# Deeper output ring over all eight PSUM banks, an earlier low-part split for the first mix chunk, and a reordered two-tile GEMM

A Trainium2 kernel in raw Bass, reviewed for correctness before it was run.

## The reference

~~~python
import math
import jax, jax.numpy as jnp
from jax import lax
import numpy as np
D_MODEL = 1024
BATCH = 1
SEQ = 1024
DEPTH = 2
DEC_BATCH = 8
DEC_SEQ = 8
PAST_LEN = 4096
PAGE_SIZE = 128
HEAD_DIM = 64
GMLP_HEADS = 8
GMLP_WIDTH = GMLP_HEADS * HEAD_DIM
CHUNK = 128
ATTN_HEADS = 8
KV_HEADS = 2
GQA_GROUP = ATTN_HEADS // KV_HEADS
ATTN_WIDTH = ATTN_HEADS * HEAD_DIM
KV_WIDTH = KV_HEADS * HEAD_DIM
WINDOW = 128
ROPE_THETA = 10000.0
MIX_WIDTH = GMLP_WIDTH + ATTN_WIDTH
IN_WIDTH = 2 * GMLP_WIDTH + ATTN_WIDTH + 2 * KV_WIDTH
D_FF = 2816
CONV_WIDTH = 3
LN_EPS = 1e-5
DEEPNORM_ALPHA = (2.0 * DEPTH) ** 0.25
DEEPNORM_BETA = (8.0 * DEPTH) ** -0.25
NEG_INF = -1e30
kernel_name = "hybrid_gmlp_swa_sink_convffn_deepnorm_step"
def layer_norm(x, g, b):
    xf = x.astype(jnp.float32)
    mu = jnp.mean(xf, axis=-1, keepdims=True)
    var = jnp.mean(jnp.square(xf - mu), axis=-1, keepdims=True)
    y = (xf - mu) * lax.rsqrt(var + LN_EPS)
    return (y * g.astype(jnp.float32) + b.astype(jnp.float32)).astype(x.dtype)
def rotary(x, pos):
    half = HEAD_DIM // 2
    inv_freq = ROPE_THETA ** (-jnp.arange(half, dtype=jnp.float32) / half)
    ang = pos.astype(jnp.float32)[:, None] * inv_freq[None, :]
    cos = jnp.cos(ang)[:, None, :]
    sin = jnp.sin(ang)[:, None, :]
    xf = x.astype(jnp.float32)
    x1, x2 = xf[..., :half], xf[..., half:]
    out = jnp.concatenate([x1 * cos - x2 * sin, x2 * cos + x1 * sin], axis=-1)
    return out.astype(x.dtype)
def chunk_spatial(v, w_s, b_s):
    L = v.shape[-3]
    wm = jnp.where(jnp.tril(jnp.ones((L, L), dtype=bool)), w_s, 0.0)
    return jnp.einsum('hts,...shc->...thc', wm.astype(v.dtype), v) + b_s.T[:, :, None].astype(v.dtype)
def sink_attention(q, k, v, q_pos, k_pos, sinks):
    scale = HEAD_DIM ** -0.5
    s = jnp.einsum('...qhgd,...shd->...hgqs', q, k).astype(jnp.float32) * scale
    diff = q_pos[..., :, None] - k_pos[..., None, :]
    mask = (diff >= 0) & (diff < WINDOW) & (k_pos[..., None, :] >= 0)
    s = jnp.where(mask[..., None, None, :, :], s, NEG_INF)
    sink = sinks.astype(jnp.float32).reshape(KV_HEADS, GQA_GROUP)[:, :, None, None]
    m = jnp.maximum(jnp.max(s, axis=-1, keepdims=True), sink)
    p = jnp.exp(s - m)
    denom = jnp.sum(p, axis=-1, keepdims=True) + jnp.exp(sink - m)
    p = (p / denom).astype(v.dtype)
    return jnp.einsum('...hgqs,...shd->...qhgd', p, v).astype(q.dtype)
def trunk_layer(x, pos, is_prompt, swa_k_prev, swa_v_prev, conv_prev,
                w_in, gmlp_ln_g, gmlp_ln_b, w_spatial, b_spatial, attn_sinks, w_out,
                ln1_g, ln1_b, w_up, conv_w, conv_b, w_down, ln2_g, ln2_b):
    Bn, T, _ = x.shape
    h = jnp.einsum('btd,de->bte', x, w_in)
    o1 = GMLP_WIDTH
    o2 = o1 + GMLP_WIDTH
    o3 = o2 + ATTN_WIDTH
    o4 = o3 + KV_WIDTH
    z_u = jax.nn.gelu(h[..., :o1], approximate=False).reshape(Bn, T, GMLP_HEADS, HEAD_DIM)
    z_v = jax.nn.gelu(h[..., o1:o2], approximate=False).reshape(Bn, T, GMLP_HEADS, HEAD_DIM)
    z_v = layer_norm(z_v, gmlp_ln_g, gmlp_ln_b)
    q = rotary(h[..., o2:o3].reshape(Bn, T, ATTN_HEADS, HEAD_DIM), pos)
    k = rotary(h[..., o3:o4].reshape(Bn, T, KV_HEADS, HEAD_DIM), pos)
    v = h[..., o4:].reshape(Bn, T, KV_HEADS, HEAD_DIM)
    if is_prompt:
        nc = T // CHUNK
        f = chunk_spatial(z_v.reshape(Bn, nc, CHUNK, GMLP_HEADS, HEAD_DIM), w_spatial, b_spatial)
        f = f.reshape(Bn, T, GMLP_HEADS, HEAD_DIM)
        nb = T // WINDOW
        qb = q.reshape(Bn, nb, WINDOW, KV_HEADS, GQA_GROUP, HEAD_DIM)
        k_cur = k.reshape(Bn, nb, WINDOW, KV_HEADS, HEAD_DIM)
        v_cur = v.reshape(Bn, nb, WINDOW, KV_HEADS, HEAD_DIM)
        k_prev = jnp.concatenate([jnp.zeros_like(k_cur[:, :1]), k_cur[:, :-1]], axis=1)
        v_prev = jnp.concatenate([jnp.zeros_like(v_cur[:, :1]), v_cur[:, :-1]], axis=1)
        k_band = jnp.concatenate([k_prev, k_cur], axis=2)
        v_band = jnp.concatenate([v_prev, v_cur], axis=2)
        start = jnp.arange(nb, dtype=jnp.int32) * WINDOW
        q_pos = start[:, None] + jnp.arange(WINDOW, dtype=jnp.int32)[None, :]
        k_pos = start[:, None] + jnp.arange(-WINDOW, WINDOW, dtype=jnp.int32)[None, :]
        attn = sink_attention(qb, k_band, v_band, q_pos, k_pos, attn_sinks)
        attn = attn.reshape(Bn, T, ATTN_HEADS, HEAD_DIM)
        new_k = k[:, -WINDOW:]
        new_v = v[:, -WINDOW:]
        conv_prefix = jnp.zeros((Bn, CONV_WIDTH - 1, 2 * D_FF), x.dtype)
    else:
        f = chunk_spatial(z_v, w_spatial[:, :T, :T], b_spatial[:, :T])
        qs = q.reshape(Bn, T, KV_HEADS, GQA_GROUP, HEAD_DIM)
        k_all = jnp.concatenate([swa_k_prev, k], axis=1)
        v_all = jnp.concatenate([swa_v_prev, v], axis=1)
        k_pos = jnp.concatenate([pos[0] - WINDOW + jnp.arange(WINDOW, dtype=jnp.int32), pos])
        attn = sink_attention(qs, k_all, v_all, pos, k_pos, attn_sinks)
        attn = attn.reshape(Bn, T, ATTN_HEADS, HEAD_DIM)
        new_k = k_all[:, -WINDOW:]
        new_v = v_all[:, -WINDOW:]
        conv_prefix = conv_prev
    gmlp_out = (z_u * f).reshape(Bn, T, GMLP_WIDTH)
    mix = jnp.concatenate([gmlp_out, attn.reshape(Bn, T, ATTN_WIDTH)], axis=-1)
    mix = jnp.einsum('bte,ed->btd', mix, w_out)
    x = layer_norm(DEEPNORM_ALPHA * x + mix, ln1_g, ln1_b)
    up = jnp.einsum('btd,df->btf', x, w_up)
    hp = jnp.concatenate([conv_prefix, up], axis=1)
    hc = conv_b + sum(conv_w[i] * hp[:, i:i + T] for i in range(CONV_WIDTH))
    new_conv = hp[:, -(CONV_WIDTH - 1):]
    g, u = hc[..., :D_FF], hc[..., D_FF:]
    y = jnp.einsum('btf,fd->btd', jax.nn.gelu(g, approximate=False) * u, w_down)
    x = layer_norm(DEEPNORM_ALPHA * x + y, ln2_g, ln2_b)
    return x, new_k, new_v, new_conv, z_v
def setup_inputs(seed: int = 0) -> dict:
    key = jax.random.key(seed)
    ks = jax.random.split(key, 24)
    def nrm(k, shape, scale):
        return jax.random.normal(k, shape, jnp.float32) * scale
    return {
        "x_prompt": nrm(ks[0], (BATCH, SEQ, D_MODEL), 1.0),
        "x_sample": nrm(ks[1], (DEC_BATCH, DEC_SEQ, D_MODEL), 1.0),
        "cache_swa_k": nrm(ks[2], (DEPTH, DEC_BATCH, WINDOW, KV_HEADS, HEAD_DIM), 1.0),
        "cache_swa_v": nrm(ks[3], (DEPTH, DEC_BATCH, WINDOW, KV_HEADS, HEAD_DIM), 1.0),
        "cache_conv": nrm(ks[4], (DEPTH, DEC_BATCH, CONV_WIDTH - 1, 2 * D_FF), 1.0),
        "w_in": nrm(ks[5], (DEPTH, D_MODEL, IN_WIDTH), D_MODEL ** -0.5),
        "gmlp_ln_g": 1.0 + nrm(ks[6], (DEPTH, GMLP_HEADS, HEAD_DIM), 0.02),
        "gmlp_ln_b": nrm(ks[7], (DEPTH, GMLP_HEADS, HEAD_DIM), 0.02),
        "w_spatial": nrm(ks[8], (DEPTH, GMLP_HEADS, CHUNK, CHUNK), 0.5 * CHUNK ** -0.5),
        "b_spatial": 1.0 + nrm(ks[9], (DEPTH, GMLP_HEADS, CHUNK), 0.02),
        "attn_sinks": nrm(ks[10], (DEPTH, ATTN_HEADS), 0.5),
        "w_out": nrm(ks[11], (DEPTH, MIX_WIDTH, D_MODEL), MIX_WIDTH ** -0.5 * DEEPNORM_BETA),
        "ln1_g": 1.0 + nrm(ks[12], (DEPTH, D_MODEL), 0.02),
        "ln1_b": nrm(ks[13], (DEPTH, D_MODEL), 0.02),
        "w_up": nrm(ks[14], (DEPTH, D_MODEL, 2 * D_FF), D_MODEL ** -0.5),
        "conv_w": nrm(ks[15], (DEPTH, CONV_WIDTH, 2 * D_FF), CONV_WIDTH ** -0.5),
        "conv_b": nrm(ks[16], (DEPTH, 2 * D_FF), 0.02),
        "w_down": nrm(ks[17], (DEPTH, D_FF, D_MODEL), D_FF ** -0.5 * DEEPNORM_BETA),
        "ln2_g": 1.0 + nrm(ks[18], (DEPTH, D_MODEL), 0.02),
        "ln2_b": nrm(ks[19], (DEPTH, D_MODEL), 0.02),
    }
def reference(x_prompt, x_sample, cache_swa_k, cache_swa_v, cache_conv,
              w_in, gmlp_ln_g, gmlp_ln_b, w_spatial, b_spatial, attn_sinks, w_out,
              ln1_g, ln1_b, w_up, conv_w, conv_b, w_down, ln2_g, ln2_b):
    pos_prompt = jnp.arange(x_prompt.shape[1], dtype=jnp.int32)
    pos_sample = PAST_LEN + jnp.arange(x_sample.shape[1], dtype=jnp.int32)
    xp, xs = x_prompt, x_sample
    kp_list, vp_list, cp_list = [], [], []
    ks_list, vs_list, cs_list, gs_list = [], [], [], []
    for l in range(DEPTH):
        weights = (w_in[l], gmlp_ln_g[l], gmlp_ln_b[l], w_spatial[l], b_spatial[l], attn_sinks[l],
                   w_out[l], ln1_g[l], ln1_b[l], w_up[l], conv_w[l], conv_b[l], w_down[l],
                   ln2_g[l], ln2_b[l])
        xp, kp, vp, cp, _ = trunk_layer(xp, pos_prompt, True, None, None, None, *weights)
        xs, kn, vn, cn, gv = trunk_layer(xs, pos_sample, False, cache_swa_k[l], cache_swa_v[l],
                                         cache_conv[l], *weights)
        kp_list.append(kp)
        vp_list.append(vp)
        cp_list.append(cp)
        ks_list.append(kn)
        vs_list.append(vn)
        cs_list.append(cn)
        gs_list.append(gv)
    new_swa_k_prompt = jnp.stack(kp_list, axis=0)
    new_swa_v_prompt = jnp.stack(vp_list, axis=0)
    new_conv_prompt = jnp.stack(cp_list, axis=0)
    new_swa_k_sample = jnp.stack(ks_list, axis=0)
    new_swa_v_sample = jnp.stack(vs_list, axis=0)
    new_conv_sample = jnp.stack(cs_list, axis=0)
    new_gmlp_v_sample = jnp.stack(gs_list, axis=0)
    return (xp, xs, new_swa_k_prompt, new_swa_v_prompt, new_conv_prompt,
            new_swa_k_sample, new_swa_v_sample, new_conv_sample, new_gmlp_v_sample)
_drawn_inputs = setup_inputs
def setup_inputs(seed=0):
    import zlib
    import numpy as np
    out = dict(_drawn_inputs(seed))
    spreads = {}
    factors = {'gmlp_ln_g': 2.733,
     'gmlp_ln_b': 2.867,
     'b_spatial': 8.0,
     'attn_sinks': 8.0,
     'conv_b': 6.132}
    for name, (base, spread) in spreads.items():
        noise = np.random.default_rng([zlib.crc32(name.encode()), seed]).standard_normal(out[name].shape)
        drawn = base * np.exp(spread * noise) if base else spread * noise
        out[name] = __import__('jax').numpy.asarray(drawn.astype(out[name].dtype))
    for name, factor in factors.items():
        out[name] = (out[name] * factor).astype(out[name].dtype)
    return out
~~~

## The kernel before

This version passed the check below.

Parts that the change does not touch are left out, as marked.

~~~python
from contextlib import ExitStack
import numpy as np
import concourse.bass as bass
from concourse import mybir
F32 = mybir.dt.float32
F32R = mybir.dt.float32r
ACT = mybir.ActivationFunctionType
ALU = mybir.AluOpType
AX = mybir.AxisListType
P = 128
D, SEQ, DEPTH, DB, DS = 1024, 1024, 2, 8, 8
HD, HEADS, KV, WINDOW, PAST = 64, 8, 2, 128, 4096
DFF = 2816
NS = DB * DS
T = SEQ + NS
KD = D // P
NB = SEQ // P
CH = [(0, 362), (362, 724), (724, T)]
CW = max(b - a for a, b in CH)
INT = 14
NZ = 10
OUTT = 3 * KD
FT = DFF // P
GR = FT // 2
UPT = 2 * FT
WT_ALL = INT + OUTT + UPT
IN0, OUT0, UP0 = 0, INT, INT + OUTT
PAIRS = WT_ALL // 2
ORDER = [0, 1, 2, 3, 4, 5, 10, 11, 12, 13, 6, 7, 8, 9]
T_ZV, T_K, T_V, T_ZU, T_Q = 0, 4, 5, 6, 10
MIX = 6
DN = 3 * KD
GD = 3 * INT + OUTT + 3 * UPT
EPS = 1e-5
ALPHA = (2.0 * DEPTH) ** 0.25
SCALE = HD ** -0.5
NEG = -1e30
XS = 4
GM_V = 10
ZC = [2, 1, 2, 1, 2, 1, 1, 0]
ZAT = [2 + sum(ZC[:b]) for b in range(NB + 1)]
LN_DVE = [(0, 0, st) for st in range(1, 7)] + [(0, 1, st) for st in range(1, 6)] \
    + [(0, 2, 1), (0, 2, 2), (0, 1, 6), (0, 2, 3), (0, 2, 4), (0, 2, 5), (0, 2, 6)] \
    + [(1, c, 2) for c in range(3)] + [(1, 0, 4), (1, 0, 5), (1, 1, 4), (1, 1, 5), (1, 0, 6), (1, 2, 4), (1, 2, 5), (1, 1, 6), (1, 2, 6)]
LN_ACT = [(0, c, st) for c in range(3) for st in range(1, 5)] \
    + [(1, c, 1) for c in range(3)] + [(1, 0, 2), (1, 0, 3), (1, 1, 2), (1, 0, 4), (1, 1, 3), (1, 2, 2), (1, 1, 4), (1, 2, 3), (1, 2, 4)]
LN_PE = [(0, c, st) for c in range(3) for st in range(1, 3)] \
    + [(1, c, st) for st in range(1, 3) for c in range(3)]
LN_SPLIT = 5
def dve_ln(l, w, c, step):
    return l * len(LN_DVE) + LN_DVE.index((w, c, step)) + 1
def act_ln(l, w, c, step):
    return l * len(LN_ACT) + LN_ACT.index((w, c, step)) + 1
def pe_ln(l, w, c, step):
    return l * len(LN_PE) + LN_PE.index((w, c, step)) + 1
def gm_at(n0, b, step):
    last = b == NB
    if step == 1:
        at = 1 if b == 0 else GM_V * (b - 1) + 5
    elif step == GM_V:
        at = GM_V * (b + 1) + (0 if last else 1)
    elif step <= 4 or last:
        at = GM_V * b + step
    else:
        at = GM_V * b + step + 1
    return n0 * GM_V + at
def out_bank(c, t):
    return (KD * c + t) % 6 if c else t % 2
def trunk(nc, x_prompt, x_sample, cache_k, cache_v, cache_conv, w_in, gmlp_g, gmlp_b, w_spatial,
          b_spatial, sinks, w_out, ln1_g, ln1_b, w_up, conv_w, conv_b, w_down, ln2_g, ln2_b,
          c_cos, c_sin, c_mask, c_smask, c_ident, c_sel,
          y_prompt, y_sample, o_kp, o_vp, o_cp, o_ks, o_vs, o_cs, o_gv):
    ctx = ExitStack()
    with ctx:
        base = 16512
        cursor = [base]
        def at(name, shape, off, dt=F32):
            return nc.alloc_sbuf_tensor_at(name, shape, dt, offset=off)
        def size(shape):
# ... lines 80 to 121 left out
        BD = at("BD", [NS, HEADS, NS], f_off + 16384)
# ... lines 123 to 147 left out
        third = size([P, KD, CW])
        mh = [at("mh0", [P, KD, CW], h_off, F32R), at("mh1", [P, KD, CW], f_off, F32R)]
        ml = [at("ml0", [P, KD, CW], h_off + third, F32R), at("ml1", [P, KD, CW], f_off + third, F32R)]
        assert 2 * third <= 6 * 4352
        sqA = at("sqA", [P, KD, CW], f_off + 2 * third)
        assert f_off + 3 * third <= end
        ah = at("ah", [P, 2, T], f_off, F32R)
        al = at("al", [P, 2, T], f_off + 8704, F32R)
        wdraw = at("wdraw", [P, D], f_off + 17408)
        wdh = at("wdh", [P, 2, D], f_off + 21504, F32R)
        wdl = at("wdl", [P, 2, D], f_off + 29696, F32R)
        assert f_off + 37888 <= end, (f_off + 37888, end)
        hg = [at(f"hg{i}", [P, T], h_off + 4352 * i) for i in range(2)]
        hu = at("hu", [P, T], h_off + 8704)
        upb = [at(f"upb{i}", [P, 2 + SEQ], h_off + 13056 + 4128 * i) for i in range(2)]
        ups = [at(f"ups{i}", [P, DB, 2 + DS], h_off + 21312 + 320 * i) for i in range(2)]
        ncv = at("ncv", [P, 4, 18], h_off + 21952)
        rowst = at("rowst", [18, 4, P], h_off + 22240)
        sqB = [at("sqB0", [P, KD, CW], h_off), at("sqB1", [P, KD, CW], f_off), at("sqB2", [P, KD, CW], f_off + third)]
        ytok = [at(f"ytok{i}", [P, D], f_off + 8192 + 4096 * i) for i in range(2)]
        mix = hT[:, MIX:MIX + KD, :]
        ps = ctx.enter_context(nc.psum_tensor("ps", [P, 8, 512], F32))
        def sem(name):
            return ctx.enter_context(nc.semaphore(name))
        S = {}
        def s(name):
            if name not in S:
                S[name] = sem(name)
            return S[name]
        for n in ("const_landed x_landed0 x_landed1 x_landed2 x_landed3 x_tr x_hi x_lo par_landed cs_landed bd_landed bd_zero par_tr "
                  "par_ev wt_tr wt_ev wt_ok w_landed0 w_landed1 w_hi w_lo gemm_done in_ev zu_ev zu_gelu gated up_ev res_ev "
                  "g_dve g_pe g_act gv_out k_sw k_rot q_sw0 q_sw1 a_pre a_sm a_max a_m a_neg a_vr a_exp a_den a_rd a_nrm "
                  "a_ptev a_oev pe_vtr pe_s pe_tr pe_pv kv_tr kv_ev kv_out kvc_landed s_pe s_dve s_act s_out c_out "
                  "m_hi m_lo ln_dve ln_act ln_pe ln_pool resid wd_landed wd_hi wd_lo conv gelu prod act_hi act_lo "
                  "rows_pe rows_ev rows_out dn_pe dn_ev y_tr y_ev0 y_ev1 y_out0 y_out1 turn pad_ok tick").split():
            s(n)
        def isreg(v):
            return not isinstance(v, int)
        def spw(sp, name, v):
            past(sp, name, v)
            if isreg(v):
                turn(sp)
        def turn(eng):
            eng.sem_inc(S["turn"], 1)
        def layers(eng, body):
            with eng.Fori(0, DEPTH) as l:
                body(l)
        rs = bass.ds
        EARLY = {n: 1 for n in ("w_lo dn_ev resid wd_lo gemm_done ln_act dn_pe g_dve kv_out pe_s pe_vtr pe_pv pe_tr "
                                "rows_pe rows_out up_ev a_ptev a_oev a_sm a_vr g_pe in_ev").split()}
        EARLY["ln_act"] = 6
        EARLY["ln_dve"] = 6
        def past(eng, name, v):
# ... lines 201 to 215 left out
        def _(sp):
            for dst, src in ((ident[:], c_ident), (mask[:], c_mask), (smask[:], c_smask), (selS[0:HEADS, :], c_sel)):
                sp.dma_start(dst, src).then_inc(S["const_landed"], 16)
            def first_pair(l):
                sp.dma_start(wraw[0][:], w_in[l, :, cols_in(0):cols_in(0) + 256].rearrange("(k p) n -> p k n", p=P))\
# ... lines 221 to 228 left out
            def body(l):
                def out_pair(l, c, m):
                    j = INT // 2 + 4 * c + m
                    load_pair(sp, l, j)
                    dst, sm, cs = wraw[j % 2], raw_sem(j), slice(256 * m, 256 * m + 256)
                    sp.dma_start(dst[:, 0:4, :], w_out[l, 0:512, cs].rearrange("(k p) n -> p k n", p=P)).then_inc(sm, 16)
                    for half in range(2):
                        sp.dma_start(dst[64 * half:64 * half + 64, 4:8, :],
                                     w_out[l, 512 + 256 * half:768 + 256 * half, cs].rearrange("(j p) n -> p j n", p=64)).then_inc(sm, 16)
                def pair_in(j):
# ... lines 239 to 241 left out
                    if c is not None:
                        sp.dma_start(dst[:], w_in[l, :, c:c + 256].rearrange("(k p) n -> p k n", p=P)).then_inc(sm, 16)
                    else:
                        q0 = 1024 + 128 * (j - 3)
# ... lines 246 to 334 left out
                def conv_rows(i):
                    spw(sp, "rows_ev", (l * GR + i + 1) * 2)
                    for n in range(2):
                        c0 = DFF * n + 256 * i
                        src = rowst[:, 2 * n:2 * n + 2, :].rearrange("r j p -> r (j p)")
                        sp.dma_start(o_cp[l, 0, :, rs(c0, 256)], src[0:2]).then_inc(S["rows_out"], 16)
                        sp.dma_start(o_cs[l, :, :, rs(c0, 256)].rearrange("b r f -> (b r) f"), src[2:18]).then_inc(S["rows_out"], 16)
                up_pair(0, 0)
                up_pair(0, 1)
# ... lines 344 to 348 left out
                    up_pair(i, 1)
                    conv_rows(i - 1)
                    down_rows(i, 0)
                    down_rows(i, 1)
                conv_rows(GR - 1)
                load_pair(sp, l + 1, 0)
                first_pair((l + 1) % DEPTH)
            layers(sp, body)
            for b in range(NB + 1):
                w = P if b < NB else NS
                past(sp, f"y_ev{b % 2}", b // 2 + 1)
                dst = y_prompt[0, b * P:(b + 1) * P, :] if b < NB else y_sample.rearrange("b t d -> (b t) d")
                sp.dma_start(dst, ytok[b % 2][0:w, :]).then_inc(S[f"y_out{b % 2}"], 16)
            past(sp, "y_out0", 16 * (NB // 2 + 1))
            past(sp, "y_out1", 16 * (NB // 2))
            past(sp, "gv_out", 16 * DEPTH)
            past(sp, "kv_out", 32 * DEPTH)
            past(sp, "c_out", 32 * DEPTH)
            past(sp, "s_out", 256 * DEPTH)
            past(sp, "rows_out", 64 * GR * DEPTH)
        @block.gpsimd
        def _(pool):
            pool.memset(ones[:], 1.0 / D).then_inc(S["pad_ok"], 1)
            pool.memset(epsT[:], EPS).then_inc(S["pad_ok"], 1)
            def lo(l, j, slot):
                past(pool, "w_hi", l * WT_ALL + j + 1)
                par_ = slot // 2
                pool.tensor_tensor(wl[slot % 2][:], wraw[par_][:, :, 128 * (slot % 2):128 * (slot % 2) + 128],
                                   wh[slot % 2][:].bitcast(F32), ALU.subtract).then_inc(S["w_lo"], 1)
            def ln_gain(l, w, c):
                a, b = CH[c]
                past(pool, "ln_dve", dve_ln(l, w, c, 5))
                turn(pool)
                for k in range(LN_SPLIT, KD):
                    g = 16 * w + k
                    e = pool.tensor_scalar(mix[:, k, a:b], mix[:, k, a:b], lnp[:, g:g + 1], lnp[:, g + 8:g + 9], ALU.mult, ALU.add)
                e.then_inc(S["ln_pool"], 1)
            def wd_lo(l, i, f):
                past(pool, "wd_hi", l * FT + 2 * i + f + 1)
                pool.tensor_tensor(wdl[:, f, :], wdraw[:], wdh[:, f, :].bitcast(F32), ALU.subtract).then_inc(S["wd_lo"], 1)
            def body(l):
                for j in range(2, 4):
                    lo(l, j, j % 4)
                past(pool, "dn_ev", l * GR * DN)
                past(pool, "par_tr", l + 1)
                turn(pool)
# ... lines 395 to 423 left out
        def _(act):
# ... lines 425 to 432 left out
            def hi(l, j, slot, landed):
                past(act, f"w_landed{slot // 2}", landed)
                past(act, "gemm_done", l * GD + filled(j - 1))
                act.activation(wh[slot % 2][:], wraw[slot // 2][:, :, 128 * (slot % 2):128 * (slot % 2) + 128],
                               ACT.Copy).then_inc(S["w_hi"], 1)
            def dmas(j):
                return 4 if j in (3, 4) else 3 if 7 <= j < 19 else 1
# ... lines 440 to 448 left out
            def ln(l, w, c, step):
# ... lines 450 to 453 left out
                if step == 1:
                    past(act, "ln_dve", dve_ln(l, w, c, 2))
                    if w and c:
                        past(act, "ln_pe", pe_ln(l, 1, 1, 1))
                    act.activation(sqb[:, :, 0:n], r, ACT.Square).then_inc(S["ln_act"], 1)
                elif step == 2:
                    past(act, "ln_pe", pe_ln(l, w, c, 2))
                    act.activation(stat[c % 2][:, 0:n], ps[:, (7, 3 + c)[w], 0:n], ACT.Sqrt, bias=epsT[:, 0:1])\
                        .then_inc(S["ln_act"], 1)
                elif step == 3:
                    past(act, "ln_dve", dve_ln(l, w, c, 5))
                    for k in range(LN_SPLIT if w or c == 2 else KD):
                        g = lnp[:, 16 * w + k:16 * w + k + 1]
                        bb = lnp[:, 16 * w + 8 + k:16 * w + 9 + k]
                        last = act.activation(r[:, k, :], r[:, k, :], ACT.Identity, scale=g, bias=bb)
                    last.then_inc(S["ln_act"], 1)
                else:
                    past(act, "ln_act", act_ln(l, w, c, 3))
                    if w or c == 2:
                        past(act, "ln_pool", 4 * l + (1 + c if w else 0) + 1)
                    act.activation(xh[:, :, a:b], r, ACT.Copy).then_inc(S["ln_act"], 1)
            def m_hi(l, c):
                a, b = CH[c]
                if c == 0:
# ... lines 478 to 485 left out
                if c == 2:
                    past(act, "gemm_done", l * GD + 3 * INT + KD)
                act.activation(mh[c % 2][:, :, 0:b - a], mix[:, :, a:b], ACT.Copy).then_inc(S["m_hi"], 1)
            def body(l):
                def evac_in(p, c):
# ... lines 491 to 512 left out
                def zu_evac(u):
                    z, (a, b) = u // 3, CH[u % 3]
                    past(act, "gemm_done", l * GD + 3 * 10 + u + 1)
                    e = act.activation(hT[:, T_ZU + z, a:b], ps[:, u % 2, 0:b - a], ACT.Copy).then_inc(S["zu_ev"], 1)
                    if u % 3 == 2:
                        hi_static(l, 10 + z + 2)
# ... lines 519 to 529 left out
                for b in range(NB):
# ... lines 531 to 542 left out
                    for hf in range(2):
                        for sl in range(2):
# ... lines 545 to 547 left out
                            dst = pTb[:, sl, :, :].rearrange("p (k f j) q -> p k f (j q)", k=2, f=2)[:, :, hf, :]
                            act.activation(dst, src, ACT.Copy).then_inc(S["a_ptev"], 1)
                    if b in (2, 6):
                        zu_gelu(b // 4)
# ... lines 552 to 595 left out
                def wd_hi(i, f):
                    past(act, "wd_landed", 16 * (l * FT + 2 * i + f + 1))
                    past(act, "dn_pe", (l * GR + i) * DN)
                    act.activation(wdh[:, f, :], wdraw[:], ACT.Copy).then_inc(S["wd_hi"], 1)
                def act_hi(i, f):
                    past(act, "prod", l * FT + 2 * i + f + 1)
                    past(act, "dn_pe", (l * GR + i) * DN)
                    act.activation(ah[:, f, :], hg[f][:], ACT.Copy).then_inc(S["act_hi"], 1)
                def group(i, last=False):
                    up_evac(i, 0)
# ... lines 606 to 627 left out
                    ln(l, w, c, st)
            for b in range(NB + 1):
                w = P if b < NB else NS
                bk = 2 * (b % 2)
                past(act, "x_tr", b + 1)
                src = ps[:, bk:bk + 2, :].rearrange("p b (k t) -> p (b k) t", t=P)[:, :, 0:w]
                act.activation(xh[:, :, b * P:b * P + w], src, ACT.Copy).then_inc(S["x_hi"], 1)
                if b >= NB - 2 and b < NB:
                    hi_static(0, b - NB + 2)
            past(act, "pad_ok", 2)
            layers(act, body)
            for b in range(1, NB, 2):
                if b >= 2:
                    past(act, "y_out1", 16 * (b // 2))
                past(act, "y_tr", b + 1)
                act.activation(ytok[1][:].rearrange("p (b q) -> p b q", q=512), ps[:, 0:2, :], ACT.Copy).then_inc(S["y_ev1"], 1)
        @block.vector
        def _(dve):
            for b in range(NB + 1):
                w = P if b < NB else NS
                bk = 2 * (b % 2)
                past(dve, "x_hi", b + 1)
                src = ps[:, bk:bk + 2, :].rearrange("p b (k t) -> p (b k) t", t=P)[:, :, 0:w]
                dve.tensor_tensor(xl[:, :, b * P:b * P + w], src, xh[:, :, b * P:b * P + w].bitcast(F32), ALU.subtract)\
                    .then_inc(S["x_lo"], 1)
            def ln(l, w, c, step):
                a, b = CH[c]
                n = b - a
                r = mix[:, :, a:b]
                d = S["ln_dve"]
                st = stat[c % 2][:, 0:n]
# ... lines 659 to 663 left out
                elif step == 2:
                    past(dve, "ln_pe", pe_ln(l, w, c, 1))
                    dve.tensor_tensor(r, r, wide(ps[:, (6, c)[w], 0:n]), ALU.subtract).then_inc(d, 1)
                elif step == 3:
                    past(dve, "ln_act", act_ln(l, w, c, 1))
                    dve.tensor_reduce(out=st, in_=sqA[:, :, 0:n].rearrange("p k w -> p w k"), op=ALU.add, axis=AX.X).then_inc(d, 1)
                elif step == 4:
                    past(dve, "ln_act", act_ln(l, w, c, 2))
                    dve.reciprocal(st, st).then_inc(d, 1)
                elif step == 5:
                    past(dve, "ln_dve", dve_ln(l, w, c, 4))
                    dve.tensor_tensor(r, r, wide(st), ALU.mult).then_inc(d, 1)
                elif step == 6:
                    past(dve, "ln_act", act_ln(l, w, c, 4))
                    dve.tensor_tensor(xl[:, :, a:b], r, xh[:, :, a:b].bitcast(F32), ALU.subtract).then_inc(d, 1)
                elif step == 7:
                    past(dve, "ln_act", act_ln(l, w, c, 4))
                    dve.tensor_scalar(r, r, ALPHA, None, ALU.mult).then_inc(S["resid"], 1)
            def body(l):
# ... lines 683 to 810 left out
                    softmax_in(b, 1)
                    past(dve, "pe_vtr", n + 1)
                    past(dve, "pe_pv", n)
                    dve.tensor_copy(vring[:, b % 2, :], ps[:, 7, 0:P]).then_inc(S["a_vr"], 1)
                    if b < NB - 1:
                        pre(b + 1)
                    if b in (3, 7):
                        gate(b // 4)
                    softmax_out(b, 0)
                    softmax_out(b, 1)
                past(dve, "kv_tr", l + 1)
                dve.tensor_copy(ktok[:], ps[:, 7, P:2 * P]).then_inc(S["kv_ev"], 1)
                sd = S["s_dve"]
                qs = qr[0][:, 0:2, :].rearrange("p a c -> p (a c)").rearrange("p (b j t) -> p j b t", j=4, t=DS)
                def seqs(x):
                    return x.rearrange("p j (b t) -> p j b t", t=DS)
                def s_after(k):
                    past(dve, "s_dve", 16 * l + k)
                past(dve, "pe_pv", (l + 1) * NB)
                dve.tensor_copy(kcT[:, :, P:P + DS], hT[:, T_K, SEQ:T].rearrange("p (b t) -> p b t", t=DS)).then_inc(sd, 1)
                past(dve, "q_sw0", (l * 5 + 5) * 64)
                for j in range(4):
                    q_in = hT[:, T_Q + j, SEQ:T].rearrange("p (b t) -> p b t", t=DS)
                    e = dve.tensor_tensor(qs[:, j], q_in, cosT[:, SEQ:T].rearrange("p (b t) -> p b t", t=DS), ALU.mult)
                e.then_inc(sd, 1)
                dve.tensor_tensor(swq[0][:, :, 0:NS], swq[0][:, :, 0:NS], sinT[:, SEQ:T].unsqueeze(1).to_broadcast([P, 4, NS]), ALU.mult)\
                    .then_inc(sd, 1)
                s_after(3)
                dve.tensor_tensor(qs, qs, seqs(swq[0][:, :, 0:NS]), ALU.add).then_inc(sd, 1)
                past(dve, "s_pe", 5 * l + 1)
                dve.tensor_copy(kvs[:], ps[0:NS, 7, 0:2 * P]).then_inc(sd, 1)
                dve.tensor_copy(vnew[:], ps[0:DS, 2:4, :].rearrange("p b (j d) -> p (b j) d", d=P)).then_inc(sd, 1)
                def samp_keys():
                    past(dve, "s_pe", 5 * l + 2)
                    dve.tensor_copy(kcT[:, :, 0:P], ps[:, 4:6, :].rearrange("p b (j s) -> p (b j) s", s=P)).then_inc(sd, 1)
                def samp_in():
                    past(dve, "s_pe", 5 * l + 3)
                    src = ps[:, 2:4, :].rearrange("p b (g k) -> p (b g) k", k=256)[:, :, 0:P + DS]
                    dve.scalar_tensor_tensor(out=Ss[:], in0=src, scalar=SCALE, in1=smask[:].unsqueeze(1).to_broadcast([P, 4, P + DS]),
                                             op0=ALU.mult, op1=ALU.add).then_inc(sd, 1)
                    s_after(8)
                    dve.tensor_reduce(out=sst[:, 0, :], in_=Ss[:], op=ALU.max, axis=AX.X).then_inc(sd, 1)
# ... lines 853 to 856 left out
                    dve.tensor_tensor(sst[:, 2, :], sst[:, 1, :], sinkp[:].to_broadcast([P, 4]), ALU.add).then_inc(sd, 1)
                def samp_out():
                    past(dve, "s_act", 2 * l + 1)
                    dve.tensor_tensor(sst[:, 5, :], sst[:, 3, :], sst[:, 4, :], ALU.add).then_inc(sd, 1)
                    s_after(12)
                    dve.reciprocal(sst[:, 5, :], sst[:, 5, :]).then_inc(sd, 1)
                    s_after(13)
                    dve.tensor_tensor(Ss[:], Ss[:], sst[:, 5, :].unsqueeze(2).to_broadcast([P, 4, P + DS]), ALU.mult).then_inc(sd, 1)
                def samp_turned():
                    past(dve, "s_pe", 5 * l + 4)
                    dve.tensor_copy(pTs[:], ps[:, 4, :].rearrange("p (g q) -> p g q", q=P)).then_inc(sd, 1)
                    dve.tensor_copy(pTn[:], ps[0:DS, 5, :].rearrange("p (g q) -> p g q", q=P)).then_inc(sd, 1)
                def m_lo(c):
                    a, b = CH[c]
                    past(dve, "m_hi", 3 * l + c + 1)
                    dve.tensor_tensor(ml[c % 2][:, :, 0:b - a], mix[:, :, a:b], mh[c % 2][:, :, 0:b - a].bitcast(F32), ALU.subtract)\
                        .then_inc(S["m_lo"], 1)
                def residual(c, t):
                    a, b = CH[c]
                    k = l * 2 * OUTT + 2 * (KD * c + t)
                    past(dve, "gemm_done", l * GD + 3 * INT + KD * c + t + 1)
                    dve.scalar_tensor_tensor(out=mix[:, t, a:b], in0=xl[:, t, a:b].bitcast(F32), scalar=ALPHA,
                                             in1=ps[:, out_bank(c, t), 0:b - a], op0=ALU.mult, op1=ALU.add).then_inc(S["res_ev"], 1)
                    past(dve, "res_ev", k + 1)
                    dve.scalar_tensor_tensor(out=mix[:, t, a:b], in0=xh[:, t, a:b].bitcast(F32), scalar=ALPHA,
                                             in1=mix[:, t, a:b], op0=ALU.mult, op1=ALU.add).then_inc(S["res_ev"], 1)
                m_lo(0)
                samp = {0: samp_keys, 2: samp_in, 3: samp_out, 4: samp_turned}
                for c in range(3):
                    for t in range(KD):
                        residual(c, t)
                        if c == 0 and t in samp:
                            samp[t]()
                        if c >= 1:
                            for st in {0: (1,), 2: (2,), 4: (3,), 5: (4, 5), 7: (6, 7) if c == 1 else ()}.get(t, ()):
                                ln(l, 0, c - 1, st)
                        if (c, t) in ((0, 6), (1, 1)):
                            m_lo(c + 1)
                for c, st in ((2, 1), (2, 2), (1, 6), (2, 3), (2, 4), (2, 5), (1, 7), (2, 6), (2, 7)):
                    ln(l, 0, c, st)
                def conv(i, sl):
                    tt = l * UPT + 4 * i + sl
                    u = sl % 2
                    ft = 2 * i + sl if sl < 2 else FT + 2 * i + sl - 2
                    dst = hg[sl] if sl < 2 else hu
                    cv = S["conv"]
                    def w(r):
                        return par[:, rs(ft, 1), r] if isreg(ft) else par[:, ft:ft + 1, r]
                    pre = (par[:, rs(ft, 1), 0:16] if isreg(ft) else par[:, ft:ft + 1, 0:16]).rearrange("p o (b r) -> p (o b) r", r=2)
                    dve.tensor_copy(ups[u][:, :, 0:2], pre).then_inc(S["tick"], 1)
                    past(dve, "up_ev", tt + 1)
                    if sl == 0:
                        past(dve, "rows_pe", (l * GR + i) * 2)
                    dve.tensor_copy(ncv[:, sl, 0:2], upb[u][:, SEQ:SEQ + 2])
                    dve.tensor_copy(ncv[:, sl, 2:18].rearrange("p (b r) -> p b r", r=2), ups[u][:, :, DS:DS + 2])\
                        .then_inc(S["tick"], 1)
                    past(dve, "tick", 2 * tt + 2)
                    if sl < 2:
# ... lines 915 to 926 left out
                def product(i, f):
# ... lines 928 to 931 left out
                    past(dve, "act_hi", n + 1)
                    dve.tensor_tensor(al[:, f, :], hg[f][:], ah[:, f, :].bitcast(F32), ALU.subtract).then_inc(S["act_lo"], 1)
                def rows_evac(i):
                    for n in range(2):
# ... lines 936 to 938 left out
                        dve.tensor_copy(rowst[:, 2 * n:2 * n + 2, :], ps[0:18, 6 + n, 0:2 * P].rearrange("p (j q) -> p j q", q=P))\
                            .then_inc(S["rows_ev"], 1)
                def down_evac(i, c, t):
                    a, b = CH[c]
                    k = KD * c + t
                    past(dve, "dn_pe", (l * GR + i) * DN + k + 1)
                    dve.tensor_tensor(mix[:, t, a:b], mix[:, t, a:b], ps[:, 6 + k % 2, 0:b - a], ALU.add).then_inc(S["dn_ev"], 1)
                def down(i):
                    for c in range(3):
# ... lines 948 to 959 left out
                rest(0)
                turn(dve)
                with dve.Fori(1, GR) as i:
                    rows_evac(i - 1)
# ... lines 964 to 966 left out
                    rest(i)
                rows_evac(GR - 1)
                for c in range(3):
                    for t in range(KD):
                        down_evac(GR - 1, c, t)
                        if (c, t) == (2, 1):
                            ln(l, 1, 0, 2)
                for w, c, st in LN_DVE[19:]:
                    ln(l, w, c, st)
            layers(dve, body)
            for b in range(0, NB + 1, 2):
                w = P if b < NB else NS
                if b >= 2:
                    past(dve, "y_out0", 16 * (b // 2))
                past(dve, "y_tr", b + 1)
                dve.tensor_copy(ytok[0][0:w, :].rearrange("p (b q) -> p b q", q=512), ps[0:w, 6:8, :]).then_inc(S["y_ev0"], 1)
        @block.tensor
        def _(pe):
            past(pe, "const_landed", 64)
            for b in range(NB + 1):
                w = P if b < NB else NS
                past(pe, f"x_landed{b % XS}", 16 * (b // XS + 1))
                if b >= 2:
                    past(pe, "x_lo", b - 1)
                for k in range(KD):
                    o = ps[:, 2 * (b % 2) + k // 4, 128 * (k % 4):128 * (k % 4) + w]
                    e = pe.transpose(o, xin[b % XS][0:w, 128 * k:128 * k + 128], ident[0:w, 0:w])
                e.then_inc(S["x_tr"], 1)
            past(pe, "x_lo", NB + 1)
            past(pe, "pad_ok", 2)
            def pass3(out, pairs):
                n = 3 * len(pairs)
                m = 0
                for (ah_, al_), (bh_, bl_) in pairs:
# ... lines 1001 to 1008 left out
            def ln(l, w, c, step):
                a, b = CH[c]
                n = b - a
                if w == 0:
                    past(pe, "ln_dve", dve_ln(l, 0, c, 2 * step - 1))
                    e = nc.tensor.matmul(ps[:, 5 + step, 0:n], ones[:], stat[c % 2][:, 0:n], start=True, stop=True)
                else:
                    if step == 1:
                        past(pe, "dn_ev", ((l + 1) * GR - 1) * DN + KD * (c + 1))
                    else:
                        past(pe, "ln_act", act_ln(l, 1, c, 1))
                    for k in range(KD):
                        rhs = mix[:, k, a:b] if step == 1 else sqB[c][:, k, 0:n]
                        e = nc.tensor.matmul(ps[:, 3 * (step - 1) + c, 0:n], ones[:], rhs, start=(k == 0), stop=(k == KD - 1))
                e.then_inc(S["ln_pe"], 1)
            def body(l):
                def chunk(j, slot, c, bank):
                    a, b = CH[c]
                    pass3(ps[:, bank, 0:b - a], [(wtile(slot, k), xtile(k, a, b)) for k in range(KD)]).then_inc(S["gemm_done"], 1)
                def two_chunks(j, c, hi_ready, lo_ready):
                    a, b = CH[c]
                    hi_ready()
                    for u in range(2):
                        past(pe, "w_lo", l * WT_ALL + j + u + 1)
                        for k in range(KD):
                            for m in range(2):
                                nc.tensor.matmul(ps[:, 3 * u + c, 0:b - a], wtile(u, k)[m], xh[:, k, a:b], start=(k == 0 and m == 0), stop=False)
                    lo_ready()
                    for u in range(2):
                        for k in range(KD):
                            e = nc.tensor.matmul(ps[:, 3 * u + c, 0:b - a], wh[u][:, k, :], xl[:, k, a:b], start=False, stop=(k == KD - 1))
                        e.then_inc(S["gemm_done"], 1)
                def gemm(j, slot, parity, free):
                    past(pe, "w_lo", l * WT_ALL + j + 1)
                    free()
                    for c in range(3):
                        chunk(j, slot, c, 3 * parity + c)
                def in_chunk(p, c):
                    if c == 0:
                        past(pe, "w_lo", l * WT_ALL + p + 1)
                        if p >= 2:
                            past(pe, "in_ev", l * NZ + p - 1)
                    chunk(IN0 + p, p, c, 3 * (p % 2) + c)
                for c in range(3):
                    two_chunks(IN0, c, lambda: past(pe, "ln_act", act_ln(l - 1, 1, c, 4)),
                               lambda: past(pe, "ln_dve", dve_ln(l - 1, 1, c, 6)))
                for c in range(3):
                    in_chunk(2, c)
                past(pe, "par_landed", 16 * n_par * (l + 1))
                turn(pe)
                for f in range(UPT):
                    e = pe.transpose(ps[:, 6 + f // 22, 20 * (f % 22):20 * (f % 22) + 20], rows[0:20, P * f:P * f + P], ident[0:20, 0:20])
# ... lines 1061 to 1224 left out
                def conv_rows(i):
                    past(pe, "tick", 2 * (l * UPT + 4 * i + 4))
                    for n in range(2):
                        if n == 0:
                            past(pe, "dn_ev", (l * GR + i) * DN)
                        for q in range(2):
                            e = pe.transpose(ps[0:18, 6 + n, P * q:P * q + P], ncv[:, 2 * n + q, :], ident[:])
                        e.then_inc(S["rows_pe"], 1)
                def down(i, norm=False):
                    past(pe, "act_lo", l * FT + 2 * i + 2)
                    past(pe, "wd_lo", l * FT + 2 * i + 2)
                    past(pe, "rows_ev", (l * GR + i + 1) * 2)
                    for c, (a, b) in enumerate(CH):
                        for t in range(KD):
# ... lines 1239 to 1241 left out
                            e = pass3(ps[:, 6 + k % 2, 0:b - a],
                                      [((wdh[:, f, P * t:P * t + P], wdl[:, f, P * t:P * t + P]), (ah[:, f, a:b], al[:, f, a:b]))
                                       for f in range(2)])
                            e.then_inc(S["dn_pe"], 1)
                            if norm and c == 2 and t == 0:
                                ln(l, 1, 0, 1)
# ... lines 1248 to 1255 left out
                past(pe, "res_ev", (l + 1) * 2 * OUTT)
                two_chunks(UP0, 2, lambda: past(pe, "ln_act", act_ln(l, 0, 2, 4)), lambda: past(pe, "ln_dve", dve_ln(l, 0, 2, 6)))
                up(0, 2)
                up(0, 3)
                turn(pe)
                with pe.Fori(1, GR) as i:
                    up(i, 0)
# ... lines 1263 to 1265 left out
                    up(i, 2)
                    up(i, 3)
                conv_rows(GR - 1)
                down(GR - 1, norm=True)
                for w, c, st in LN_PE[7:]:
                    ln(l, w, c, st)
            layers(pe, body)
            for b in range(NB + 1):
                w = P if b < NB else NS
                done = next(c for c in range(3) if b * P + w <= CH[c][1])
                past(pe, "ln_act", act_ln(DEPTH - 1, 1, done, 3))
                past(pe, "ln_pool", 4 * (DEPTH - 1) + done + 2)
                bk = (6, 0)[b % 2]
                if b >= 2:
                    past(pe, f"y_ev{b % 2}", b // 2)
                for k in range(KD):
                    e = pe.transpose(ps[0:w, bk + k // 4, 128 * (k % 4):128 * (k % 4) + 128], mix[:, k, b * P:b * P + w], ident[:])
                e.then_inc(S["y_tr"], 1)
def constants():
    half = HD // 2
    inv = (np.float32(10000.0) ** (-np.arange(half, dtype=np.float32) / np.float32(half))).astype(np.float32)
    pos = np.concatenate([np.arange(SEQ), np.tile(PAST + np.arange(DS), DB)]).astype(np.float32)
    ang = (pos[None, :] * inv[:, None]).astype(np.float32)
    cos, sin = np.cos(ang), np.sin(ang)
    cosT = np.concatenate([cos] * 4, axis=0).astype(np.float32)
    sinT = np.concatenate([-sin, sin] * 2, axis=0).astype(np.float32)
    q, k = np.arange(P)[:, None], np.arange(P)[None, :]
# ... lines 1293 to 1304 left out
_INS = ["x_prompt", "x_sample", "cache_swa_k", "cache_swa_v", "cache_conv", "w_in", "gmlp_ln_g", "gmlp_ln_b", "w_spatial",
        "b_spatial", "attn_sinks", "w_out", "ln1_g", "ln1_b", "w_up", "conv_w", "conv_b", "w_down", "ln2_g", "ln2_b"]
_OUTS = [(1, SEQ, D), (DB, DS, D), (DEPTH, 1, WINDOW, KV, HD), (DEPTH, 1, WINDOW, KV, HD), (DEPTH, 1, 2, 2 * DFF),
         (DEPTH, DB, WINDOW, KV, HD), (DEPTH, DB, WINDOW, KV, HD), (DEPTH, DB, 2, 2 * DFF), (DEPTH, DB, DS, HEADS, HD)]
def kernel(**inputs):
    import concourse.bacc as bacc
# ... lines 1311 to 1313 left out
    for name in _INS:
        a = np.ascontiguousarray(inputs[name])
        arrays[f"in_{name}"] = a
        args.append(nc.dram_tensor(f"in_{name}", a.shape, F32, kind="ExternalInput").ap())
    for name, a in constants().items():
        arrays[f"in_{name}"] = a
        args.append(nc.dram_tensor(f"in_{name}", a.shape, F32, kind="ExternalInput").ap())
    for i, shape in enumerate(_OUTS):
        args.append(nc.dram_tensor(f"out_{i}", shape, F32, kind="ExternalOutput").ap())
# ... lines 1323 to 1326 left out
~~~

## The change

The final transpose and store now cycle through four PSUM bank pairs and four `ytok` staging buffers instead of two, so TensorE, the two evacuating engines and the output DMAs overlap further. The low half of the first mix chunk is computed before the sample rotary work on VectorE, so the out projection's low products can start sooner. `two_chunks` finishes the first weight tile, low products included, before it starts the second, so the first tile's evacuation begins earlier.

~~~diff
--- before.py
+++ after.py
@@ -63,8 +63,9 @@
         at = GM_V * b + step
     else:
         at = GM_V * b + step + 1
     return n0 * GM_V + at
+YBANK = [0, 6, 2, 4]
 def out_bank(c, t):
     return (KD * c + t) % 6 if c else t % 2
 def trunk(nc, x_prompt, x_sample, cache_k, cache_v, cache_conv, w_in, gmlp_g, gmlp_b, w_spatial,
           b_spatial, sinks, w_out, ln1_g, ln1_b, w_up, conv_w, conv_b, w_down, ln2_g, ln2_b,
@@ -163,9 +164,9 @@
         ups = [at(f"ups{i}", [P, DB, 2 + DS], h_off + 21312 + 320 * i) for i in range(2)]
         ncv = at("ncv", [P, 4, 18], h_off + 21952)
         rowst = at("rowst", [18, 4, P], h_off + 22240)
         sqB = [at("sqB0", [P, KD, CW], h_off), at("sqB1", [P, KD, CW], f_off), at("sqB2", [P, KD, CW], f_off + third)]
-        ytok = [at(f"ytok{i}", [P, D], f_off + 8192 + 4096 * i) for i in range(2)]
+        ytok = [at(f"ytok{i}", [P, D], f_off + 8192 + 4096 * i) for i in range(4)]
         mix = hT[:, MIX:MIX + KD, :]
         ps = ctx.enter_context(nc.psum_tensor("ps", [P, 8, 512], F32))
         def sem(name):
             return ctx.enter_context(nc.semaphore(name))
@@ -178,9 +179,9 @@
                   "par_ev wt_tr wt_ev wt_ok w_landed0 w_landed1 w_hi w_lo gemm_done in_ev zu_ev zu_gelu gated up_ev res_ev "
                   "g_dve g_pe g_act gv_out k_sw k_rot q_sw0 q_sw1 a_pre a_sm a_max a_m a_neg a_vr a_exp a_den a_rd a_nrm "
                   "a_ptev a_oev pe_vtr pe_s pe_tr pe_pv kv_tr kv_ev kv_out kvc_landed s_pe s_dve s_act s_out c_out "
                   "m_hi m_lo ln_dve ln_act ln_pe ln_pool resid wd_landed wd_hi wd_lo conv gelu prod act_hi act_lo "
-                  "rows_pe rows_ev rows_out dn_pe dn_ev y_tr y_ev0 y_ev1 y_out0 y_out1 turn pad_ok tick").split():
+                  "rows_pe rows_ev rows_out dn_pe dn_ev y_tr y_ev0 y_ev1 y_out0 y_out1 y_out2 y_out3 turn pad_ok tick").split():
             s(n)
         def isreg(v):
             return not isinstance(v, int)
         def spw(sp, name, v):
@@ -357,11 +358,11 @@
             for b in range(NB + 1):
                 w = P if b < NB else NS
                 past(sp, f"y_ev{b % 2}", b // 2 + 1)
                 dst = y_prompt[0, b * P:(b + 1) * P, :] if b < NB else y_sample.rearrange("b t d -> (b t) d")
-                sp.dma_start(dst, ytok[b % 2][0:w, :]).then_inc(S[f"y_out{b % 2}"], 16)
-            past(sp, "y_out0", 16 * (NB // 2 + 1))
-            past(sp, "y_out1", 16 * (NB // 2))
+                sp.dma_start(dst, ytok[b % 4][0:w, :]).then_inc(S[f"y_out{b % 4}"], 16)
+            for q in range(4):
+                past(sp, f"y_out{q}", 16 * len(range(q, NB + 1, 4)))
             past(sp, "gv_out", 16 * DEPTH)
             past(sp, "kv_out", 32 * DEPTH)
             past(sp, "c_out", 32 * DEPTH)
             past(sp, "s_out", 256 * DEPTH)
@@ -636,12 +637,13 @@
                     hi_static(0, b - NB + 2)
             past(act, "pad_ok", 2)
             layers(act, body)
             for b in range(1, NB, 2):
-                if b >= 2:
-                    past(act, "y_out1", 16 * (b // 2))
+                if b >= 4:
+                    past(act, f"y_out{b % 4}", 16 * (b // 4))
                 past(act, "y_tr", b + 1)
-                act.activation(ytok[1][:].rearrange("p (b q) -> p b q", q=512), ps[:, 0:2, :], ACT.Copy).then_inc(S["y_ev1"], 1)
+                bk = YBANK[b % 4]
+                act.activation(ytok[b % 4][:].rearrange("p (b q) -> p b q", q=512), ps[:, bk:bk + 2, :], ACT.Copy).then_inc(S["y_ev1"], 1)
         @block.vector
         def _(dve):
             for b in range(NB + 1):
                 w = P if b < NB else NS
@@ -819,16 +821,23 @@
                     softmax_out(b, 0)
                     softmax_out(b, 1)
                 past(dve, "kv_tr", l + 1)
                 dve.tensor_copy(ktok[:], ps[:, 7, P:2 * P]).then_inc(S["kv_ev"], 1)
+                def m_lo(c):
+                    a, b = CH[c]
+                    past(dve, "m_hi", 3 * l + c + 1)
+                    dve.tensor_tensor(ml[c % 2][:, :, 0:b - a], mix[:, :, a:b], mh[c % 2][:, :, 0:b - a].bitcast(F32), ALU.subtract)\
+                        .then_inc(S["m_lo"], 1)
                 sd = S["s_dve"]
                 qs = qr[0][:, 0:2, :].rearrange("p a c -> p (a c)").rearrange("p (b j t) -> p j b t", j=4, t=DS)
                 def seqs(x):
                     return x.rearrange("p j (b t) -> p j b t", t=DS)
                 def s_after(k):
                     past(dve, "s_dve", 16 * l + k)
                 past(dve, "pe_pv", (l + 1) * NB)
                 dve.tensor_copy(kcT[:, :, P:P + DS], hT[:, T_K, SEQ:T].rearrange("p (b t) -> p b t", t=DS)).then_inc(sd, 1)
+                past(dve, "s_pe", 5 * l + 1)
+                m_lo(0)
                 past(dve, "q_sw0", (l * 5 + 5) * 64)
                 for j in range(4):
                     q_in = hT[:, T_Q + j, SEQ:T].rearrange("p (b t) -> p b t", t=DS)
                     e = dve.tensor_tensor(qs[:, j], q_in, cosT[:, SEQ:T].rearrange("p (b t) -> p b t", t=DS), ALU.mult)
@@ -836,9 +845,8 @@
                 dve.tensor_tensor(swq[0][:, :, 0:NS], swq[0][:, :, 0:NS], sinT[:, SEQ:T].unsqueeze(1).to_broadcast([P, 4, NS]), ALU.mult)\
                     .then_inc(sd, 1)
                 s_after(3)
                 dve.tensor_tensor(qs, qs, seqs(swq[0][:, :, 0:NS]), ALU.add).then_inc(sd, 1)
-                past(dve, "s_pe", 5 * l + 1)
                 dve.tensor_copy(kvs[:], ps[0:NS, 7, 0:2 * P]).then_inc(sd, 1)
                 dve.tensor_copy(vnew[:], ps[0:DS, 2:4, :].rearrange("p b (j d) -> p (b j) d", d=P)).then_inc(sd, 1)
                 def samp_keys():
                     past(dve, "s_pe", 5 * l + 2)
@@ -865,13 +873,8 @@
                 def samp_turned():
                     past(dve, "s_pe", 5 * l + 4)
                     dve.tensor_copy(pTs[:], ps[:, 4, :].rearrange("p (g q) -> p g q", q=P)).then_inc(sd, 1)
                     dve.tensor_copy(pTn[:], ps[0:DS, 5, :].rearrange("p (g q) -> p g q", q=P)).then_inc(sd, 1)
-                def m_lo(c):
-                    a, b = CH[c]
-                    past(dve, "m_hi", 3 * l + c + 1)
-                    dve.tensor_tensor(ml[c % 2][:, :, 0:b - a], mix[:, :, a:b], mh[c % 2][:, :, 0:b - a].bitcast(F32), ALU.subtract)\
-                        .then_inc(S["m_lo"], 1)
                 def residual(c, t):
                     a, b = CH[c]
                     k = l * 2 * OUTT + 2 * (KD * c + t)
                     past(dve, "gemm_done", l * GD + 3 * INT + KD * c + t + 1)
@@ -879,9 +882,8 @@
                                              in1=ps[:, out_bank(c, t), 0:b - a], op0=ALU.mult, op1=ALU.add).then_inc(S["res_ev"], 1)
                     past(dve, "res_ev", k + 1)
                     dve.scalar_tensor_tensor(out=mix[:, t, a:b], in0=xh[:, t, a:b].bitcast(F32), scalar=ALPHA,
                                              in1=mix[:, t, a:b], op0=ALU.mult, op1=ALU.add).then_inc(S["res_ev"], 1)
-                m_lo(0)
                 samp = {0: samp_keys, 2: samp_in, 3: samp_out, 4: samp_turned}
                 for c in range(3):
                     for t in range(KD):
                         residual(c, t)
@@ -975,12 +977,13 @@
                     ln(l, w, c, st)
             layers(dve, body)
             for b in range(0, NB + 1, 2):
                 w = P if b < NB else NS
-                if b >= 2:
-                    past(dve, "y_out0", 16 * (b // 2))
+                if b >= 4:
+                    past(dve, f"y_out{b % 4}", 16 * (b // 4))
                 past(dve, "y_tr", b + 1)
-                dve.tensor_copy(ytok[0][0:w, :].rearrange("p (b q) -> p b q", q=512), ps[0:w, 6:8, :]).then_inc(S["y_ev0"], 1)
+                bk = YBANK[b % 4]
+                dve.tensor_copy(ytok[b % 4][0:w, :].rearrange("p (b q) -> p b q", q=512), ps[0:w, bk:bk + 2, :]).then_inc(S["y_ev0"], 1)
         @block.tensor
         def _(pe):
             past(pe, "const_landed", 64)
             for b in range(NB + 1):
@@ -1032,10 +1035,10 @@
                         past(pe, "w_lo", l * WT_ALL + j + u + 1)
                         for k in range(KD):
                             for m in range(2):
                                 nc.tensor.matmul(ps[:, 3 * u + c, 0:b - a], wtile(u, k)[m], xh[:, k, a:b], start=(k == 0 and m == 0), stop=False)
-                    lo_ready()
-                    for u in range(2):
+                        if u == 0:
+                            lo_ready()
                         for k in range(KD):
                             e = nc.tensor.matmul(ps[:, 3 * u + c, 0:b - a], wh[u][:, k, :], xl[:, k, a:b], start=False, stop=(k == KD - 1))
                         e.then_inc(S["gemm_done"], 1)
                 def gemm(j, slot, parity, free):
@@ -1274,11 +1277,13 @@
                 w = P if b < NB else NS
                 done = next(c for c in range(3) if b * P + w <= CH[c][1])
                 past(pe, "ln_act", act_ln(DEPTH - 1, 1, done, 3))
                 past(pe, "ln_pool", 4 * (DEPTH - 1) + done + 2)
-                bk = (6, 0)[b % 2]
-                if b >= 2:
-                    past(pe, f"y_ev{b % 2}", b // 2)
+                bk = YBANK[b % 4]
+                if b == 3:
+                    past(pe, "ln_act", act_ln(DEPTH - 1, 1, 2, 2))
+                if b >= 4:
+                    past(pe, f"y_ev{b % 2}", b // 2 - 1)
                 for k in range(KD):
                     e = pe.transpose(ps[0:w, bk + k // 4, 128 * (k % 4):128 * (k % 4) + 128], mix[:, k, b * P:b * P + w], ident[:])
                 e.then_inc(S["y_tr"], 1)
 def constants():
~~~

## The check

The check is the build for the chip, then a run in the instruction-level simulator with its race detector on. The run must end, and the outputs must be finite and agree with the reference within bounds. The ways it can end:

A. it passes
B. a data race: two accesses to the same memory (SBUF, PSUM or DRAM) that nothing orders, a PSUM bank conflict among them
C. a semaphore race: a wait that different increments can meet, or an increment or clear that is not ordered with a wait and can change what the wait sees
D. deadlock or hang: instructions wait on each other for ever, whether the build finds the cycle, the simulator stops, or the run times out
E. NaN or inf turns up in an output or on the way
F. wrong values: finite, but they differ from the reference by more than the check allows
G. a read of memory that was never written or still holds another tile's data, or an access out of bounds
H. the build refuses the kernel: no space, an operand or instruction that the hardware rules do not allow, or a check of the builder such as low-precision accumulation
I. the chip stops the program with an error

## The review, before the run

**Final PSUM ring.** `YBANK = [0, 6, 2, 4]` sends b%4 = 0, 1, 2, 3 to banks 0-1, 6-7, 2-3 and 4-5. The last layer norm leaves means in banks 0-2, read by VectorE, and variances in banks 3-5, read by ScalarE.
- b=0 waits for ScalarE step (1,0,3), which waits for VectorE (1,0,5). In `LN_DVE` all three (1,c,2) mean reads come before that, so banks 0-2 are free.
- b=1 uses banks 6-7. Their last readers are `rows_evac` and `down_evac`, all earlier than (1,0,5) on VectorE.
- b=2 uses bank 3, read by ScalarE (1,0,2). It waits for (1,1,3), which is later in `LN_ACT`.
- b=3 uses banks 4-5. Bank 5 is read by (1,2,2), which comes after (1,1,3), so the ordinary wait is not enough. `if b == 3: past(pe, "ln_act", act_ln(DEPTH - 1, 1, 2, 2))` covers it. TensorE has already issued every `LN_PE` step, so this wait cannot close a cycle.

**Bank reuse.** `past(pe, f"y_ev{b % 2}", b // 2 - 1)` gives b=4: y_ev0≥1 (b=0), b=5: y_ev1≥1 (b=1), b=6: 2 (b=2), b=7: 2 (b=3), b=8: 3 (b=4). Each names the previous user of that pair.

**Staging buffers.** The four `ytok` span f_off+8192 to f_off+24576, below the asserted f_off+37888.
- They overlay, among others, `sqB1`, `sqB2`, `al`, `wdraw`, part of `wdh[:, 0]` and the start of `sqA`.
- TensorE reads `sqB`, `al` and `wdh` before its first `y_tr`. GPSIMD's reads of `wdraw` and `wdh` reach TensorE through `wd_lo`. Both evacuators wait on `y_tr`.
- Reuse waits: b=4 and b=8 need y_out0 of 16 and 32; b=5, 6, 7 need 16 on y_out1, y_out2, y_out3. Only one DMA per semaphore is in flight at each wait.
- Final totals are 48, 32, 32, 32, matching `16 * len(range(q, NB + 1, 4))`.
- Two more names make about 91 semaphores, under the 256 on the core, of which some are reserved.

**`two_chunks`.** Each u has its own bank, 3u+c, and the accumulation order inside each bank is unchanged.
- Increment order is still (c,u), so tile 0 ends at count 5 and tile 1 at 6.
- At count 5 `wl[1]` is now still to be read, which was not so before. Its next writer is `lo` for tile 3, which waits on `w_hi`. ScalarE needs `wh[1]` free for that, and `wh[1]` was busy until count 6 in the old order too.
- The set of waits is the same and one increment comes earlier, so there is no new cycle.

**Early `m_lo(0)`: data.** CW is 364, so `ml[0]` covers h_off+11648 to h_off+23296: the end of z_v, all of T_K and the first 384 columns of T_V.
- Attention reads of K and V end before `pe_pv` reaches (l+1)*NB.
- TensorE's sample K/V transposes end at `past(dve, "s_pe", 5 * l + 1)`, which moved ahead of the write.
- VectorE's own read of T_K into `kcT` comes earlier on the same engine. A same-engine read followed by a write already stands unsynchronised in ln steps 6 and 7.
- Sample V columns start past column 384, and the later q operations read T_Q columns from 1024 on.

**Early `m_lo(0)`: consumers.** `m_lo` no longer implies that banks 7 and 2-3 were copied to `kvs` and `vnew`. The first out GEMMs use `t % 2`, banks 0 and 1. Sample scores into banks 2-3 need the cache keys in `kcT`, which is s_dve 7 and implies 5 and 6. The `s_dve` numbering is unchanged.

**Least trust.** VectorE now blocks on `m_hi` before s_dve 2 to 6. If ScalarE's hidden c==0 waits in `m_hi` needed one of those counts, it would deadlock.
- `mh[0]` covers only z_v slots 0-2 and reads columns 0-361, none of which those steps touch.
- Tiles 14 and 15 are split in `zu_evac`, so no further weight split has to precede `m_hi(0)`.
- The sample exp needs `samp_in`, which already followed `m_lo(0)` in the old order.
- The hidden waits before `mh[1]`, which overlays the f region, are the second unknown.

Numerics are unchanged, and no new uninitialised read appears.

Chances: A 0.79, B 0.07, C 0.02, D 0.07, E 0.005, F 0.02, G 0.01, H 0.01, I 0.005.

Forecast: A

## The result

The version failed with a data race.

~~~text
RaceCondition: Single-core race (core 0)
WRITE(ml0_114) without proper synchronization with prior op READ(hT_51) which is DVE instruction #278, but this WRITE is only synchronized with DVE instructions through #277.
Prior Instruction I-3681 : DVE TensorCopy wait:S[pe_pv]>=R[DVE_tmp_3678] out=[dt.float32@kcT_106_set+128:[[1088, 128], [136, 8], [1, 8]]] in=[dt.float32@hT_51_set+5376:[[15232, 128], [1, 64]]]  update:S[s_dve]++1
Current Instruction I-3686 : DVE TensorTensor wait:S[m_hi]>=R[DVE_tmp_3683] out=[dt.float32r@ml0_114_set:[[2912, 128], [364, 8], [1, 362]]] in=[dt.float32@hT_51_set+6528:[[15232, 128], [1088, 8], [1, 362]], dt.float32@mh0_112_set:[[2912, 128], [364, 8], [1, 362]]] op=AluOpType.subtract  update:S[m_lo]++1
~~~

## The repair

A later version passed the same check. Against the failing version:

~~~diff
--- before.py
+++ after.py
@@ -830,18 +830,19 @@
                 sd = S["s_dve"]
                 qs = qr[0][:, 0:2, :].rearrange("p a c -> p (a c)").rearrange("p (b j t) -> p j b t", j=4, t=DS)
                 def seqs(x):
                     return x.rearrange("p j (b t) -> p j b t", t=DS)
                 def s_after(k):
                     past(dve, "s_dve", 16 * l + k)
                 past(dve, "pe_pv", (l + 1) * NB)
                 dve.tensor_copy(kcT[:, :, P:P + DS], hT[:, T_K, SEQ:T].rearrange("p (b t) -> p b t", t=DS)).then_inc(sd, 1)
                 past(dve, "s_pe", 5 * l + 1)
+                s_after(1)
                 m_lo(0)
                 past(dve, "q_sw0", (l * 5 + 5) * 64)
                 for j in range(4):
                     q_in = hT[:, T_Q + j, SEQ:T].rearrange("p (b t) -> p b t", t=DS)
                     e = dve.tensor_tensor(qs[:, j], q_in, cosT[:, SEQ:T].rearrange("p (b t) -> p b t", t=DS), ALU.mult)
                 e.then_inc(sd, 1)
                 dve.tensor_tensor(swq[0][:, :, 0:NS], swq[0][:, :, 0:NS], sinT[:, SEQ:T].unsqueeze(1).to_broadcast([P, 4, NS]), ALU.mult)\
                     .then_inc(sd, 1)
                 s_after(3)
~~~

## Why

**The fault.** The change moves `m_lo(0)` up to stand just behind the first sample copy:

`dve.tensor_copy(kcT[:, :, P:P + DS], hT[:, T_K, SEQ:T].rearrange("p (b t) -> p b t", t=DS)).then_inc(sd, 1)`

That copy reads the sample keys from `hT`. `m_lo(0)` then writes `ml[0]`, which is laid over the same bytes. Both run on VectorE, and nothing makes the write wait for the copy to complete.

**The overlap.** `third` is 8 × 364 × 4 = 11648 bytes, so `ml0` begins 2912 elements past `h_off`. Where `hT` begins is left out; `assert 2 * third <= 6 * 4352` and the tool's report fit a start at `h_off`.
- The read covers `hT` elements 5376 to 5439, which is 4 × 1088 + 1024 and 64 long, as in `hT_51_set+5376`.
- The write has eight rows of 362 at a step of 364. Its row 6 covers 2912 + 2184 = 5096 to 5457.
- All 64 key elements therefore lie in row 6.

**Why it was ordered before.** `m_lo(0)` used to stand after the whole rotary block, behind `s_after(3)`. That waits for `s_dve` at 16l + 3, and the key copy gives the first of those three increments, so its completion was known.

In the new place three waits stand near the write, and none supplies that fact.
- `past(dve, "pe_pv", (l + 1) * NB)` stands before the copy.
- `past(dve, "s_pe", 5 * l + 1)` covers TensorE's transposes.
- `past(dve, "m_hi", 3 * l + c + 1)` covers ScalarE's split.

The producers' hidden lines could have carried the copy's completion, but the tool settles that they do not. The write "is only synchronized with DVE instructions through #277", and the read is #278. The detector does not take program order on the engine as enough for this pair.

**The repair.** The one added line is `s_after(1)` before `m_lo(0)`. It waits for `s_dve` to reach 16l + 1, which is the increment attached to the key copy. That increment follows the copy's completion, so its read has ended before the write begins. The `s_dve` numbers stay as they were, because a wait adds no increment. This is a real order between the two accesses, not a way of hiding them, and the version with it passed the same check.

**What has nothing to do with it.** The repair leaves these as they were, and the passing run includes them:
- the `YBANK` ring, the four `ytok` buffers and their semaphores;
- the extra `ln_act` wait at b = 3;
- the new order inside `two_chunks`;
- the early `past(dve, "s_pe", 5 * l + 1)`.

That run also closes the review's fear that blocking on `m_hi` early might deadlock.

**Not settled.** In layer norm, step 6 reads `r` and step 7 rewrites it right behind, at c == 1, t == 7. No printed wait on VectorE's own progress stands between them, yet the passing versions contain the pair. There the read and the write use one access pattern over one tensor. Here they use different patterns over two aliased tensors. Whether that is the detector's distinction is not shown, and the body of `past` is left out. Putting `m_lo(0)` after `s_after(3)` instead should also order the pair.

## On a chip

Harm looks unlikely but is not excluded: the Trainium skill's PSUM page calls VectorE's queue strict FIFO, the read is 64 elements long, and the first overlapping write is element 6 × 362 + 280 = 2452 of its own stream. The skill's VectorE page measures wrong data from a missing wait on one engine only for a read after a write, so for this write after a read the judgement rests on the code and that queue order, with no measurement shown.

## The review in hindsight

The review found the right pair and let it go. It worked out that `ml[0]` covers all of T_K, and wrote: "VectorE's own read of T_K into `kcT` comes earlier on the same engine. A same-engine read followed by a write already stands unsynchronised in ln steps 6 and 7."

The unchecked assumption was that one accepted pair shows the check accepts every write after a read on one engine. Steps 6 and 7 use the same slice `r`, element for element. The new pair reads 64 elements of `hT` and writes eight rows of 362 through another tensor laid over it. The precedent was not of the same kind.

The code gave a stronger sign. In the old order `s_after(3)` stood between the copy and `m_lo(0)`, and it covered the copy's increment. Listing which waits a moved line leaves behind would have shown `s_after(3)` lost with no printed wait on `s_dve` in its place. The review instead checked that "The `s_dve` numbering is unchanged", which is true but answers another question.

Its remaining conclusions on the output ring, `two_chunks` and the absence of a deadlock agree with the later passing run. It named the hidden `m_hi` waits as least trustworthy, while this pair needed no hidden line to be doubted.

## What to carry to other kernels

When an instruction moves up, list every wait it used to stand behind and ask which earlier access each one covered, waits on the engine's own semaphore among them. For buffers that share bytes, order a later write after an earlier read even on one engine: wait on the increment attached to the reading instruction. One unsynchronised pair that passes the race detector is no licence for another whose access patterns or tensors differ.
